# A change to a kernel

A Trainium2 kernel in raw Bass. Each change is traced through the code before it is run; then its result is given, and at the end why.

## The inputs

From the reference program:

~~~python
D_MODEL = 1024
BATCH = 1
SEQ = 1024
DEPTH = 1
CTX_LEN = 256
GRID_W = 64
CHUNK = 64
NORM_EPS = 1e-6
GDN_HEADS = 4
GDN_DK = 128
GDN_DV = 128
GDN_QKV = 3 * GDN_HEADS * GDN_DK
GLA_HEADS = 4
GLA_DK = 64
GLA_DV = 128
GLA_RANK = 16
GLA_NORMALIZER = 16.0
D_FF = 2816
SPLITS = (GDN_HEADS * GDN_DK, GDN_HEADS * GDN_DK, GDN_HEADS * GDN_DV, GDN_HEADS * GDN_DV,
          2 * GDN_HEADS, 2 * GDN_HEADS,
          GLA_HEADS * GLA_DK, GLA_HEADS * GLA_DK, GLA_HEADS * GLA_DV, GLA_HEADS * GLA_DV, 2 * GLA_RANK)
D_IN_PROJ = sum(SPLITS)
MIX_WIDTH = GDN_HEADS * GDN_DV + GLA_HEADS * GLA_DV
kernel_name = "hybrid_gdn_gla_prefix_dit"
_drawn_inputs = setup_inputs
def setup_inputs(seed: int = 0) -> dict:
    key = jax.random.key(seed)
    ks = jax.random.split(key, 24)
    n = jax.random.normal
    d = D_MODEL
    dt = jnp.exp(jax.random.uniform(ks[9], (DEPTH, 2, GDN_HEADS), minval=math.log(1e-3), maxval=math.log(0.1)))
    return {
        "x": n(ks[0], (BATCH, SEQ, d), jnp.float32),
        "c": n(ks[1], (BATCH, d), jnp.float32),
        "ctx": n(ks[2], (BATCH, CTX_LEN, d), jnp.float32),
        "c_ctx": n(ks[3], (d,), jnp.float32),
        "w_mod": n(ks[4], (DEPTH, d, 6 * d), jnp.float32) * d ** -0.5,
        "b_mod": n(ks[5], (DEPTH, 6 * d), jnp.float32) * 0.01,
        "norm1": 1.0 + 0.02 * n(ks[6], (DEPTH, d), jnp.float32),
        "w_in": n(ks[7], (DEPTH, d, D_IN_PROJ), jnp.float32) * d ** -0.5,
        "gdn_conv": n(ks[8], (DEPTH, 3, GDN_QKV), jnp.float32) * 3 ** -0.5,
        "gdn_a_log": jnp.log(jax.random.uniform(ks[10], (DEPTH, 2, GDN_HEADS), minval=1.0, maxval=16.0)),
        "gdn_dt_bias": dt + jnp.log(-jnp.expm1(-dt)),
        "gdn_norm": 1.0 + 0.02 * n(ks[11], (DEPTH, GDN_DV), jnp.float32),
        "gla_w_gk": n(ks[12], (DEPTH, 2, GLA_RANK, GLA_HEADS * GLA_DK), jnp.float32) * GLA_RANK ** -0.5,
        "gla_b_gk": 0.1 * n(ks[13], (DEPTH, 2, GLA_HEADS * GLA_DK), jnp.float32),
        "gla_norm": 1.0 + 0.02 * n(ks[14], (DEPTH, GLA_DV), jnp.float32),
        "w_out": n(ks[15], (DEPTH, MIX_WIDTH, d), jnp.float32) * MIX_WIDTH ** -0.5,
        "norm2": 1.0 + 0.02 * n(ks[16], (DEPTH, d), jnp.float32),
        "w_up": n(ks[17], (DEPTH, d, 2 * D_FF), jnp.float32) * d ** -0.5,
        "ffn_conv": n(ks[18], (DEPTH, 3, 3, 2 * D_FF), jnp.float32) / 3.0,
        "ffn_conv_b": 0.01 * n(ks[19], (DEPTH, 2 * D_FF), jnp.float32),
        "w_down": n(ks[20], (DEPTH, D_FF, d), jnp.float32) * D_FF ** -0.5,
        "final_norm": 1.0 + 0.02 * n(ks[21], (d,), jnp.float32),
    }
def setup_inputs(seed=0):
    import zlib
    import numpy as np
    out = dict(_drawn_inputs(seed))
    spreads = {}
    factors = {'b_mod': 3.04,
     'norm1': 3.637,
     'gdn_norm': 22.363,
     'gla_b_gk': 2.762,
     'gla_norm': 25.128,
     'norm2': 14.099,
     'ffn_conv_b': 31.667,
     'final_norm': 7.215}
    for name, (base, spread) in spreads.items():
        noise = np.random.default_rng([zlib.crc32(name.encode()), seed]).standard_normal(out[name].shape)
        drawn = base * np.exp(spread * noise) if base else spread * noise
        out[name] = __import__('jax').numpy.asarray(drawn.astype(out[name].dtype))
    for name, factor in factors.items():
        out[name] = (out[name] * factor).astype(out[name].dtype)
    return out
~~~

## The kernel

This version passes the check below. Parts that the changes do not touch are left out, as marked.

~~~python
from contextlib import ExitStack
import concourse.bass as bass
from concourse import mybir
F32 = mybir.dt.float32
F32R = mybir.dt.float32r
U8 = mybir.dt.uint8
BF16 = mybir.dt.bfloat16
ACT = mybir.ActivationFunctionType
ALU = mybir.AluOpType
AX_X = mybir.AxisListType.X
P = 128
D = 1024
# ... lines 13 to 16 left out
NL = LAT // P
NC = CTX // P
NT = NL + NC
# ... lines 20 to 46 left out
def steps(eng, first, n, body, unroll=2):
# ... lines 48 to 62 left out
def program(nc, x, c, ctx, c_ctx, w_mod, b_mod, norm1, w_in, gdn_conv, gdn_a_log, gdn_dt_bias, gdn_norm,
# ... lines 64 to 66 left out
    def place(name, shape, kb, dt=F32):
        return nc.alloc_sbuf_tensor_at(name, shape, dt, offset=BASE + int(kb * 1024))
    es = ExitStack()
    with es:
        sems = []
        def sem(name):
            sems.append(nc.alloc_semaphore(name))
            return sems[-1]
# ... lines 75 to 78 left out
        PS = es.enter_context(nc.psum_tensor("PS", [P, 8, 512], F32))
# ... lines 80 to 93 left out
        both = place("both", [P, LEVELS + 1, P], 4.75, U8)
# ... lines 95 to 204 left out
        with nc.Block() as block:
            @block.sync
            def _(sp):
# ... lines 208 to 211 left out
                def x_rows(q, t0, t1):
                    sp.dma_start(xt[:, t0:t1, :], x_tok.rearrange("(t p) n -> p t n", p=P)[:, t0:t1, :]).then_inc(s_xin[q], 16)
# ... lines 214 to 270 left out
            def _(g):
# ... lines 272 to 284 left out
                for dst, base, step in ((tri[:, 0, :], 0, 1), (tri[:, 1, :], 0, -1), (suf[:, 0, :], -1, -1), (suf[:, 1, :], -1, 1)):
                    g.affine_select(out=dst, in_=ones[:, :], compare_op=ALU.is_ge, fill=0.0, base=base,
                                    pattern=[[step, P]], channel_multiplier=-step).then_inc(s_cst, 1)
# ... lines 288 to 321 left out
            def _(pe):
# ... lines 323 to 407 left out
                def first(kind, b, turns):
# ... lines 409 to 420 left out
                first(0, 1, ()).then_inc(s_mm[0], 1)
# ... lines 422 to 424 left out
                first(1, 2, ()).then_inc(s_mm[1], 1)
# ... lines 426 to 442 left out
            def _(a):
# ... lines 444 to 448 left out
                a.sem_inc(s_hta, 2)
# ... lines 450 to 456 left out
                def root0(t0, t1):
                    a.wait_ge(s_xs, t1)
                    a.activation(rms[:, t0:t1], ssq[:, t0:t1], ACT.Sqrt, scale=1.0 / D, bias=epsc[:, :]).then_inc(s_xr, 1)
# ... lines 460 to 482 left out
                a.sem_inc(s_bank[0], 1)
                a.sem_inc(s_bank[1], 1)
# ... lines 485 to 529 left out
                for b, (t0, w) in enumerate(PARTS[1]):
                    a.wait_ge(s_lm_, b + 1)
                    a.activation(lrab[:, t0:t0 + w], PS[0:48, b, 0:w], ACT.Copy).then_inc(s_le, 1)
            @block.vector
            def _(v):
                v.sem_inc(s_htv, 2)
                v.wait_ge(s_sc, 2)
                for k in range(KT):
                    if k % 4 == 0:
                        v.wait_ge(s_wm[0][k // 4], 16)
                    for w in range(2):
                        if k:
                            v.wait_ge(s_mac, 2 * k - 1 + w)
                            v.scalar_tensor_tensor(out=mac[:, w, :], in0=wm[0][:, k, :], scalar=scol[:, k, w:w + 1], in1=mac[:, w, :],
                                                   op0=ALU.mult, op1=ALU.add).then_inc(s_mac, 1)
# ... lines 545 to 556 left out
                def normed(n, t0, t1):
                    v.wait_ge(s_xr, n)
                    v.reciprocal(rstd[:, t0:t1], rms[:, t0:t1]).then_inc(s_xi, 1)
# ... lines 560 to 574 left out
                v.tensor_tensor(mods[:, 0:2 * KT, :], PS[:, 6, 0:4 * KT].rearrange("p (a b) -> p a b", b=2),
                                bc(vcol[:, BMOD:BMOD + 2 * KT], 2), ALU.add).then_inc(s_mod, 1)
# ... lines 577 to 596 left out
                v.sem_inc(s_bank[2], 1)
# ... lines 598 to 605 left out
                def conv(kind, h):
# ... lines 607 to 609 left out
                    for j in (0, 2):
                        v.wait_ge(s_cs[kind], h * 3 + (1 if j == 0 else 2))
                        v.scalar_tensor_tensor(out=cv[kind][:, 0:n], in0=raw[kind][:, j:j + n], scalar=tap(j, kind, h),
                                               in1=cv[kind][:, 0:n], op0=ALU.mult, op1=ALU.add).then_inc(s_cs[kind], 1)
# ... lines 614 to 632 left out
                def part(i):
                    g_, kh = divmod(i, 2)
                    v.wait_ge(s_m2[i % 2], 16 * (i // 2) + 16)
                    for k in range(4):
                        kk = 4 * kh + k
                        if kk:
                            v.wait_ge(s_ma, 4 * i + k)
                            v.scalar_tensor_tensor(out=macc[:, g_, :], in0=wm2[i % 2][:, k, :], scalar=scol[:, kk, 0:1], in1=macc[:, g_, :],
                                                   op0=ALU.mult, op1=ALU.add).then_inc(s_ma, 1)
# ... lines 642 to 697 left out
        rows = place("rows", [2 * NT * H, 2, P], 180)
# ... lines 699 to 742 left out
        S = [place(f"S{d}", [P, HW], 51 + 2 * d) for d in range(2)]
# ... lines 744 to 784 left out
        with nc.Block() as block:
            @block.sync
            def _(sp):
# ... lines 788 to 807 left out
                def feed(b):
# ... lines 809 to 811 left out
                    if b == 1:
                        sp.wait_ge(s_um, UNIT[("D", 3, 2)] + 1)
# ... lines 814 to 828 left out
                sp.dma_start(gc_rows.rearrange("d m (h x) -> (d m h) x", h=H), rows[:, 0, :]).then_inc(s_rd, 16)
                sp.dma_start(nb_rows.rearrange("(q x) -> q x", x=P), rows[:, 1, :]).then_inc(s_rd, 16)
# ... lines 831 to 1108 left out
            def _(a):
# ... lines 1110 to 1138 left out
                def decay(j):
                    d, p = divmod(j, 2)
                    a.wait_ge(s_ue, UNIT[("D", j, 2)] + 1)
# ... lines 1142 to 1199 left out
                def whole(t, d):
                    r = slice(64 * d, 64 * d + 64)
                    a.wait_ge(s_p2[d], t + 1)
                    a.activation(heads(xt_of(t, d)[r, :])[:, :, 64 - 64 * d:128 - 64 * d],
                                 PS[r, 4 * d + 3, 256:512].rearrange("p (h x) -> p h x", h=H), ACT.Copy).then_inc(s_x2[d], 1)
# ... lines 1205 to 1217 left out
                def vcopy(t, d):
# ... lines 1219 to 1221 left out
                    a.activation(Vn[d][:, :], PS[:, 4 * d + 2, :], ACT.Copy).then_inc(s_vc[d], 1)
# ... lines 1223 to 1245 left out
            def _(g):
# ... lines 1247 to 1252 left out
                def mask(m):
                    u = m % 3
                    for d in range(2):
                        g.wait_ge(s_gr[u][d], 16 * (m // 3) + 16)
                        g.tensor_tensor(heads(GR[u][d][:, :]), heads(GR[u][d][:, :]),
                                        mneg[:, d, :].unsqueeze(1).to_broadcast([P, H, P]), ALU.add).then_inc(s_grp[d], 1)
                def turned(b):
# ... lines 1260 to 1263 left out
                    else:
                        g.wait_ge(s_um, UNIT[("D", 3, 2)] + 1)
# ... lines 1266 to 1296 left out
                def context_args(i):
# ... lines 1298 to 1300 left out
                    for d in range(2):
                        at_ = (NL + (i if d == 0 else NC - 1 - i)) * P
                        last = at_ + (P - 1 if d == 0 else 0)
                        g.tensor_tensor(KC[i][d][:, :, :], gP[:, d, :, last:last + 1].to_broadcast([P, 2, P]),
                                        gP[:, d, :, at_:at_ + P], ALU.subtract).then_inc(s_ca, 1)
# ... lines 1306 to 1321 left out
            def _(v):
# ... lines 1323 to 1325 left out
                v.tensor_scalar(mneg[:, :, :], tri[:, :, :], -1.0, 1e30, ALU.add, ALU.mult).then_inc(s_mn, 1)
                v.wait_ge(s_cm, 2)
                def decay(j):
# ... lines 1329 to 1331 left out
                    v.scalar_tensor_tensor(out=z, in0=z, scalar=0.0, in1=ga[:, :], op0=ALU.min, op1=ALU.subtract).then_inc(s_zs, 1)
                    v.wait_ge(s_zs, 2 * j + 1)
                    zv = z if d == 0 else gP[:, d, p, ::-1]
                    v.tensor_tensor_scan(zv, cmask[:, :], zv, 0.0, ALU.mult, ALU.add).then_inc(s_zs, 1)
# ... lines 1336 to 1349 left out
                def mask(m):
                    for d in range(2):
                        v.wait_ge(s_gr[m % 3][d], 16 * (m // 3) + 16)
                        v.tensor_tensor(heads(GR[m % 3][d][:, :]), heads(GR[m % 3][d][:, :]),
                                        mneg[:, d, :].unsqueeze(1).to_broadcast([P, H, P]), ALU.add).then_inc(s_grm[d], 1)
                def solve(b, between):
# ... lines 1356 to 1364 left out
                    for j in range(BLK - 1):
# ... lines 1366 to 1370 left out
                        v.tensor_tensor(so[b % 2][0:2 * n, j + 1:BLK, 0:w], so[b % 2][0:2 * n, j + 1:BLK, 0:w], blk[b % 2][0:2 * n, 0:r, 0:w],
                                        ALU.add).then_inc(s_sv, 1)
# ... lines 1373 to 1379 left out
                v.tensor_tensor(gtmp[:, 0, :, :], ab[:, :, 0:8], hbias[:, 0, :].unsqueeze(1).to_broadcast([P, NT, 8]),
                                ALU.add).then_inc(s_gd, 1)
                v.wait_ge(s_ga, 4)
                v.scalar_tensor_tensor(out=gtmp[:, 0, :, :], in0=gtmp[:, 0, :, :], scalar=0.0, in1=gtmp[:, 1, :, :],
                                       op0=ALU.max, op1=ALU.add).then_inc(s_cm, 1)
# ... lines 1385 to 1401 left out
                v.tensor_copy(rows[:, :, :], PS[0:2 * NT * H, 3, 256:512].rearrange("p (a x) -> p a x", a=2)).then_inc(s_rc, 1)
# ... lines 1403 to 1464 left out
                def out_add(t, d):
# ... lines 1466 to 1469 left out
                    else:
                        v.wait_ge(s_oa[1 - d], NL - i)
                        v.tensor_tensor(og[:, c, :], PS[:, 4 * d + 1, :], og[:, c, :], ALU.add).then_inc(s_oa[d], 1)
# ... lines 1473 to 1531 left out
        x1_dram = nc.dram_tensor("x1_spill", (LAT, D), F32, kind="Internal").ap()
        wolo = place("wolo", [P, KT, D], 15, F32R)
        wohi = place("wohi", [P, KT, D], 95, F32R)
# ... lines 1535 to 1541 left out
        xr = [place(f"xr{i}", [P, D], 127 + 4 * i) for i in range(2)]
        gy = place("gy", [P, D], 135)
        gbc = place("gbc", [P, D], 191)
        osq = place("osq", [P, 2 * H, P], 199)
        osq0 = place("osq0", [P, 2 * H, P], 86)
        xn2 = place("xn2", [P, D], 203)
# ... lines 1548 to 1564 left out
        mrow_dram = nc.dram_tensor("modulation_row", (4 * D,), F32, kind="Internal").ap()
# ... lines 1566 to 1572 left out
        s_5z, s_5rt, s_5ri, s_5n, s_5u = sem("x1_squares"), sem("x1_root"), sem("x1_rstd"), sem("x1_normed"), sem("x1_turned")
        s_5va, s_5vv = sem("h2_by_act"), sem("h2_by_dve")
        s_hh, s_hlp, s_hlv = sem("h2_high"), sem("h2_low_by_pool"), sem("h2_low_by_dve")
        s_6w = [[sem(f"w_up_in{k}{i}") for i in range(2)] for k in range(2)]
# ... lines 1577 to 1583 stand in the diff
        PRODUCTS7 = ("A11 B11", "A12 B21", "S2 T2", "S1 T1", "S3 T3", "S4 B22", "A22 T4")
        STEPS7 = len(PRODUCTS7) * KH
# ... lines 1586 to 1608 stand in the diff
        fsb = place("fsb", [P, NL], 207.0625)
        fea = place("fea", [P, NL], 207.125)
        frt = place("frt", [P, NL], 207.1875)
# ... lines 1612 to 1636 stand in the diff
        s_7s = sem("s1_s2_s4_s3_step")
        S2_FROM, S4_FROM, S3_FROM = KH, 2 * KH, 3 * KH
        s_7f, s_7p = sem("down_step_done"), sem("down_product_done")
        s_7b = [sem(f"down_token_tile_done{i}") for i in range(TT)]
        s_7p1, s_7q = sem("product_copied"), sem("down_banks_read")
        s_7g = sem("y00_y11_y01_gated")
        s_7xa = [sem(f"x1_added{i}") for i in range(3)]
        s_7m, s_7e, s_7fg = sem("bank_gated"), sem("y_second_done"), sem("y11_gained")
        s_7sq, s_7fe = sem("final_squares"), sem("first_means")
        s_7r, s_7i, s_7o, s_7o2 = sem("final_roots"), sem("final_rstd"), sem("final_by_dve"), sem("final_by_act")
# ... lines 1647 to 1662 left out
        with nc.Block() as block:
            @block.sync
            def _(sp):
# ... lines 1666 to 1704 left out
                for t in range(2, NL + 2):
                    if t + 1 < NL:
                        og_row(t + 1)
                    if t == 2:
# ... lines 1709 to 1711 left out
                        sp.dma_start(gbc[:, :], mrow_dram[0:D].rearrange("(o n) -> o n", o=1).to_broadcast([P, D])).then_inc(s_gbc, 16)
# ... lines 1713 to 1725 left out
                    for k in range(2):
                        sp.wait_ge(s_6m[k], f - 1)
                        sp.dma_start(wu[k][f % 2][:, :, :],
                                     wupv[:, :, f * P + k * FF:(f + 1) * P + k * FF]).then_inc(s_6w[k][f % 2], 16)
# ... lines 1730 to 1753 stand in the diff
                for i in range(2):
# ... lines 1755 to 1772 stand in the diff
                    sp.wait_ge(s_7o, 2 * t + 1)
                    store(t, 0, y00)
                    sp.wait_ge(s_7o, 2 * t + 2)
                    store(t, 1, y01)
                for t in range(TT, NL):
                    sp.wait_ge(s_7o2, t - TT + 1)
                    store(t, 1, y11)
                    sp.wait_ge(s_7o, TT + t + 1)
                    store(t, 0, y10)
                sp.wait_ge(s_out, 32 * NL)
            @block.gpsimd
            def _(g):
                g.sem_inc(s_lK, 1)
                g.sem_inc(s_lp, 1)
                def k_args(i):
                    for d in range(2):
# ... lines 1789 to 1792 left out
                        g.tensor_tensor(Ek[d][:, :, :], gP[:, d, :, at(last, 1)].to_broadcast([P, 2, P]),
                                        gP[:, d, :, at(at_, P)], ALU.subtract).then_inc(s_da[d], 1)
# ... lines 1795 to 1804 left out
                def body(i, t):
                    gf, gb, kk = (gP[:, 0, :, at(i * P, P)], gP[:, 1, :, at(i * P, P)], gk[:, :, at(i * P, P)])
                    for l in range(LEVELS + 1):
                        if l < LEVELS:
# ... lines 1809 to 1812 left out
                            g.tensor_tensor(e[:, :, :, 0, :], borders(gf, 0, m, nb), halves(gf, m)[:, :, :, 0, :], ALU.subtract)
                            g.tensor_tensor(e[:, :, :, 1, :], borders(gb, 1, m, nb), halves(gb, m)[:, :, :, 1, :],
                                            ALU.subtract).then_inc(s_lk, 1)
                        if l >= 1:
# ... lines 1817 to 1819 left out
                            elif i:
# ... lines 1821 to 1828 left out
                def low(f):
                    for k in range(2):
                        g.wait_ge(s_wh[k], f + 1)
                        g.tensor_tensor(wlo[k][f % 2][:, :, :], wu[k][f % 2][:, :, :], whi[k][f % 2][:, :, :],
                                        ALU.subtract).then_inc(s_wl[k], 1)
                def add(t):
                    g.wait_ge(s_xr[t % 2], 16 * (t // 2) + 16)
                    g.wait_ge(s_5x, t + 1)
                    g.tensor_tensor(xr[t % 2][:, :], xr[t % 2][:, :], gy[:, :], ALU.add).then_inc(s_5a, 1)
                def h2_low(t):
                    g.wait_ge(s_hh, t + 1)
                    g.tensor_tensor(h2lo[:, TORD[t], :, :], h2T[:, TORD[t], :, :], h2hi[:, TORD[t], :, :], ALU.subtract).then_inc(s_hlp, 1)
                for t in range(NL):
                    add(t)
# ... lines 1843 to 1845 left out
                        h2_low(t - 1)
                low(1)
                def gated(f):
# ... lines 1849 to 1857 stand in the diff
                    g.wait_ge(s_7h, s + 1)
# ... lines 1859 to 1868 stand in the diff
                                accum_op=ALU.add).then_inc(s_7xa[n], 16)
# ... lines 1870 to 1892 stand in the diff
                x1_added(1, y11, 1, 1)
                x1_added(2, y01, 0, 1)
                g.wait_ge(s_7n, 16)
                for t in range(TT):
                    g.wait_ge(s_7sq, TT + t + 1)
                    g.tensor_tensor(y11[:, t, :], y11[:, t, :], fng[:, HALF:D], ALU.mult).then_inc(s_7fg, 1)
            @block.tensor
            def _(pe):
# ... lines 1901 to 2070 left out
                def ready(s):
                    if s < HEAD7:
                        pe.wait_ge(s_7lp, s + 1)
                    else:
                        pe.wait_ge(s_7lv, low_made7(s))
                def part(s, t):
                    p, j, u = at7(s)
                    b = 4 * (p % 2) + t
                    fresh = p in (0, 1, 3) and j == 0
                    tok = slice(t * P, (t + 1) * P)
                    pe.matmul(PS[:, b, :], ahi7[u][:, tok], rhi7[u][:, :], start=fresh, stop=False, skip_group_check=True)
                    pe.matmul(PS[:, b, :], ahi7[u][:, tok], rlo7[u][:, :], start=False, stop=False, skip_group_check=True)
                    return pe.matmul(PS[:, b, :], alo7[u][:, tok], rhi7[u][:, :], start=False, stop=(j == KH - 1), skip_group_check=True)
                def banks_free(p, t):
                    if p < 2:
                        pe.wait_ge(s_6v[t // 2], FT - 1 + p)
                    elif p in (2, 4, 5):
                        pe.wait_ge(s_7p1, p // 2 if p < 5 else 3)
                    else:
                        pe.wait_ge(s_7q, p // 3)
                for s in range(STEPS7 - TAIL7):
                    p, j, u = at7(s)
                    ready(s)
                    for t in range(TT):
                        if j == 0:
                            banks_free(p, t)
                        mm = part(s, t)
                    mm.then_inc(s_7f, 1)
                    if j == KH - 1:
                        pe.sem_inc(s_7p, 1)
                for s in range(STEPS7 - TAIL7, STEPS7):
                    ready(s)
                for t in range(TT):
                    for s in range(STEPS7 - TAIL7, STEPS7):
                        mm = part(s, t)
                    mm.then_inc(s_7b[t], 1)
            @block.scalar
            def _(a):
# ... lines 2109 to 2113 left out
                def gate_copy(n, half):
                    a.wait_ge(s_m4, 2 * n + half + 1)
                    a.activation(sz[:, 4 * half:4 * half + 4, n, :], PS[:, 3, :].rearrange("p (t x) -> p t x", x=P), ACT.Copy).then_inc(s_c4, 1)
# ... lines 2117 to 2119 left out
                def k_copies(t):
                    a.wait_ge(s_t2[1], t + 1)
                    for d in range(2):
                        a.wait_ge(s_t2[d], t + 1)
                        a.activation(Kdt[d][:, :, :].rearrange("p a n -> p (a n)"), PS[:, 2, 2 * d * P:2 * (d + 1) * P], ACT.Copy).then_inc(s_kd2[d], 1)
# ... lines 2125 to 2151 left out
                def high(f):
                    for k in range(2):
                        a.wait_ge(s_6w[k][f % 2], 16 * (f // 2) + 16)
                        a.activation(whi[k][f % 2][:, :, :], wu[k][f % 2][:, :, :], ACT.Copy).then_inc(s_wh[k], 1)
# ... lines 2156 to 2176 left out
                def w_high(k):
                    a.wait_ge(s_wo[k], 16)
                    a.activation(wohi[:, k, :], wo[:, k, :], ACT.Copy).then_inc(s_woh, 1)
                def y_high(t):
# ... lines 2181 to 2183 left out
                    a.activation(yhi[t % 2][:, :, :], yT[t % 2][:, :, :], ACT.Copy).then_inc(s_5h, 1)
# ... lines 2185 to 2191 left out
                def h2_high(t):
                    a.wait_ge(s_5vv, t + 1)
                    a.wait_ge(s_5va, t + 1)
                    a.activation(h2hi[:, TORD[t], :, :], h2T[:, TORD[t], :, :], ACT.Copy).then_inc(s_hh, 1)
                def second(t):
# ... lines 2197 to 2201 left out
                    a.activation(rt2[:, :], ss2[:, :], ACT.Sqrt, scale=1.0 / D, bias=epsc[:, :]).then_inc(s_5rt, 1)
# ... lines 2203 to 2234 left out
                h2_high(NL - 2)
                second(NL - 1)
                h2_evac(NL - 1)
                h2_high(NL - 1)
# ... lines 2239 to 2258 stand in the diff
                        a.wait_ge(s_6g, KH + j + 1)
                    elif p == 2:
                        a.wait_ge(s_7s, S2_FROM + j + 1)
                    elif p == 4:
                        a.wait_ge(s_7s, S3_FROM + j + 1)
                    elif p == 5:
                        a.wait_ge(s_7s, S4_FROM + j + 1)
                    a.activation(ahi7[u][:, :], a_of(s), ACT.Copy).then_inc(s_7ah, 1)
# ... lines 2267 to 2269 left out
                def square(n, t, y, sums):
                    if n >= 2:
                        a.wait_ge(s_7sq, n - 1)
                    a.activation(sqj[n % 2][:, :], y[:, t % TT, :], ACT.Square, accum_out=sums[:, t:t + 1]).then_inc(s_7sq, 1)
                def root(t):
                    a.wait_ge(s_7fe, 1 + t // TT)
                    a.wait_ge(s_7sq, NL + t + 1)
                    a.activation(frt[:, t:t + 1], fsb[:, t:t + 1], ACT.Sqrt, scale=1.0 / D, bias=fea[:, t:t + 1]).then_inc(s_7r, 1)
# ... lines 2278 to 2286 left out
                centre(1, FT - 1)
                high7(2)
                silu(FT - 1)
                for s in range(3, STEPS7):
                    high7(s)
                    if s == KH + 3:
                        a.wait_ge(s_7p, 1)
                        a.activation(p1c[:, :, :], PS[:, 0:TT, :], ACT.Copy).then_inc(s_7p1, 1)
                    if s == 3 * KH + 3:
                        a.wait_ge(s_7p, 3)
                        a.activation(p16[:, :, :], PS[:, 0:TT, :], ACT.Copy).then_inc(s_7p1, 1)
                    if s == 4 * KH + 3:
# ... lines 2299 to 2313 stand in the diff
                    root(t)
                def scaled_y11(t):
                    a.wait_ge(s_7i, t + 1)
                    a.wait_ge(s_7fg, t - TT + 1)
                    a.activation(y11[:, t - TT, :], y11[:, t - TT, :], ACT.Copy, scale=frs[:, t:t + 1]).then_inc(s_7o2, 1)
                for t in range(TT, NL):
                    a.wait_ge(s_7e, t - TT + 1)
                    square(NL + t, t, y10, fsb)
# ... lines 2322 to 2326 left out
            def _(v):
                def reduced(t):
                    v.wait_ge(s_5q, t + 1)
                    v.tensor_reduce(oss[:, :], (osq if t else osq0)[:, :, :], AX_X, ALU.add).then_inc(s_5s, 1)
# ... lines 2331 to 2339 left out
                def q_args(l, at_):
                    gf, gb = gP[:, 0, :, at(at_, P)], gP[:, 1, :, at(at_, P)]
# ... lines 2342 to 2344 left out
                    v.tensor_tensor(e[:, :, :, 1, :], halves(gf, m)[:, :, :, 1, :], borders(gf, 0, m, nb), ALU.subtract)
                    v.tensor_tensor(e[:, :, :, 0, :], halves(gb, m)[:, :, :, 0, :], borders(gb, 1, m, nb),
                                    ALU.subtract).then_inc(s_lq, 1)
                def add_o(d, i, seed):
# ... lines 2349 to 2355 left out
                    else:
                        ad = v.tensor_tensor(o, PS[:, 4 + d, :], o, ALU.add)
# ... lines 2358 to 2441 left out
                def y_low(t):
                    v.wait_ge(s_5h, t + 1)
                    v.tensor_tensor(ylo[t % 2][:, :, :], yT[t % 2][:, :, :], yhi[t % 2][:, :, :], ALU.subtract).then_inc(s_5l, 1)
# ... lines 2445 to 2469 left out
                def w_low(half, k):
                    c = slice(half * 512, (half + 1) * 512)
                    v.wait_ge(s_woh, k + 1)
                    v.tensor_tensor(wolo[:, k, c], wo[:, k, c], wohi[:, k, c], ALU.subtract).then_inc(s_wolv[half], 1)
# ... lines 2474 to 2477 left out
                v.tensor_tensor(mrow8[:, :], PS[0:8, 5, :], bm8[:, :], ALU.add).then_inc(s_md, 1)
# ... lines 2479 to 2488 left out
                v.scalar_tensor_tensor(out=gain[:, 2 * KT:3 * KT], in0=mods[:, 4 * KT:5 * KT, 0], scalar=1.0,
                                       in1=vcol[:, NORM2:NORM2 + KT], op0=ALU.add, op1=ALU.mult).then_inc(s_mc, 1)
# ... lines 2491 to 2510 left out
                v.tensor_tensor(h2lo[:, NL - 1, :, :], h2T[:, NL - 1, :, :], h2hi[:, NL - 1, :, :], ALU.subtract).then_inc(s_hlv, 1)
                def taps(k, f):
# ... lines 2513 to 2516 left out
                    for n, j in enumerate(TAPS):
# ... lines 2518 to 2522 left out
                        tp = v.scalar_tensor_tensor(out=t_[:, r0:r1, c0:c1], in0=up[:, r0 + dr:r1 + dr, c0 + dc:c1 + dc],
                                                    scalar=tap_col(j, k, f), in1=t_[:, r0:r1, c0:c1],
                                                    op0=ALU.mult, op1=ALU.add)
                        tp.then_inc(s_6t[k] if n < len(TAPS) - 1 else s_6v[k], 1)
                for f in range(FT):
                    for k in range(2):
                        taps(k, f)
# ... lines 2530 to 2536 stand in the diff
                    return v.scalar_tensor_tensor(out=out, in0=first, scalar=-1.0, in1=second, op0=ALU.mult, op1=ALU.subtract)
                def s1_of(j):
                    if j == 0:
                        v.wait_ge(s_6g, FT)
                    v.tensor_tensor(tok_half(j, 1), tok_half(KH + j, 1), tok_half(j, 1), ALU.subtract).then_inc(s_7s, 1)
# ... lines 2542 to 2546 left out
                def s4_of(j):
                    v.wait_ge(s_7s, S2_FROM + j + 1)
                    v.wait_ge(s_7lv, low_made7(KH + j))
                    less(tok_half(KH + j, 0), tok_half(j, 0), tok_half(KH + j, 0)).then_inc(s_7s, 1)
                def s3_of(j):
                    v.wait_ge(s_7s, S4_FROM + j + 1)
                    v.wait_ge(s_7lv, low_made7(2 * KH + j))
                    less(tok_half(j, 0), tok_half(j, 0), tok_half(KH + j, 1)).then_inc(s_7s, 1)
                def gate_row(c):
                    return gb[c][:, :].unsqueeze(1).to_broadcast([P, TT, HALF])
                def gated_y(n, y, c):
                    v.tensor_tensor(y, y, gate_row(c), ALU.mult).then_inc(s_7g, 1)
                def sums_at(s):
                    n = s - 7
                    if 0 <= n < 4 * KH:
                        (s1_of, s2_of, s4_of, s3_of)[n // KH](n % KH)
                for s in range(HEAD7, STEPS7):
                    sums_at(s)
                    low7(s)
                    if s == 2 * KH + 3:
                        v.wait_ge(s_7p, 2)
                        v.wait_ge(s_7p1, 1)
                        v.tensor_tensor(y00[:, :, :], PS[:, TT:2 * TT, :], p1c[:, :, :], ALU.add).then_inc(s_7q, 1)
                    if s == 4 * KH + 8:
                        v.wait_ge(s_7c, 32)
                        v.wait_ge(s_7q, 1)
                        gated_y(0, y00[:, :, :], 0)
                    if s == 5 * KH + 3:
                        v.wait_ge(s_7p, 5)
                        v.wait_ge(s_7p1, 3)
                        less(y11, PS[:, 0:TT, :], p5c[:, :, :]).then_inc(s_7q, 1)
                    if s == 5 * KH + 5:
                        v.wait_ge(s_7q, 2)
                        gated_y(1, y11, 1)
                    if s == 6 * KH + 3:
                        v.wait_ge(s_7p, 6)
                        v.wait_ge(s_7p1, 3)
                        less(y01, PS[:, TT:2 * TT, :], p16[:, :, :]).then_inc(s_7q, 1)
                        v.wait_ge(s_7q, 3)
                        gated_y(2, y01, 1)
                def first_means(i):
                    tt = slice(i * TT, (i + 1) * TT)
                    v.wait_ge(s_7sq, TT * (i + 1))
                    v.tensor_scalar(fea[:, tt], fsa[:, tt], 1.0 / D, EPS, ALU.mult, ALU.add).then_inc(s_7fe, 1)
# ... lines 2591 to 2594 left out
                def finish(t, c, y):
                    v.scalar_tensor_tensor(out=y[:, t % TT, :], in0=y[:, t % TT, :], scalar=frs[:, t:t + 1],
                                           in1=fng[:, c * HALF:(c + 1) * HALF], op0=ALU.mult, op1=ALU.mult).then_inc(s_7o, 1)
                def second_half(t):
                    b = t - TT
                    v.wait_ge(s_7b[b], 1)
                    v.tensor_tensor(y10[:, b, :], PS[:, b, :], gb[0][:, :], ALU.mult).then_inc(s_7m, 1)
# ... lines 2602 to 2604 left out
                    v.tensor_tensor(y10[:, b, :], y10[:, b, :], xq[:, b, :], ALU.add).then_inc(s_7e, 1)
# ... lines 2606 to 2608 left out
                for t in range(TT):
                    rstd(t)
                    finish(t, 0, y00)
                    finish(t, 1, y01)
                for t in range(TT, NL):
                    second_half(t)
                    if t > TT:
                        rstd(t - 1)
                        finish(t - 1, 0, y10)
                rstd(NL - 1)
                finish(NL - 1, 0, y10)
_INS = ["x", "c", "ctx", "c_ctx", "w_mod", "b_mod", "norm1", "w_in", "gdn_conv", "gdn_a_log", "gdn_dt_bias", "gdn_norm",
        "gla_w_gk", "gla_b_gk", "gla_norm", "w_out", "norm2", "w_up", "ffn_conv", "ffn_conv_b", "w_down", "final_norm"]
def kernel(**inputs):
# ... lines 2623 to 2628 left out
    for name in _INS:
        a = _np.ascontiguousarray(inputs[name])
        arrays[f"in_{name}_dram"] = a
        args.append(nc.dram_tensor(f"in_{name}_dram", a.shape, _mybir.dt.from_np(a.dtype), kind="ExternalInput").ap())
# ... lines 2633 to 2636 left out
~~~

## The check

Each version is built for the chip and then run in the instruction-level simulator with its race detector on. The run must end, and the outputs must be finite and agree with the reference within bounds. A version can fail by a data race, a semaphore race, a deadlock, NaN or inf, wrong values, a read of memory that it has not written, or a refusal by the build. The simulator fills memory that was never written with NaN and refuses most reads of bytes that still belong to an earlier tile.

## Change 1, to the kernel above

~~~diff
--- before.py
+++ after.py
@@ -1577,7 +1577,7 @@
         s_6m, s_6c, s_6t, s_6v = two("up_product"), two("up_centre_tap"), two("up_tap_step"), two("up_taps_done")
         s_6s, s_6g = sem("up_silu"), sem("gated_product")
         s_wh, s_wl = [sem(f"w_up_high{k}") for k in range(2)], [sem(f"w_up_low{k}") for k in range(2)]
-        NB7 = 4
+        NB7 = 6
         HALF = LAT // 2
         TT = HALF // P
         KH = FT // 2
@@ -1586,23 +1586,23 @@
         GROUPS7 = ((0, 4), (4, 8), (8, KH))
         TAIL7 = 4
         HEAD7 = 6
-        STEP_AT = (175, 183, 15, 23)
+        STEP_AT = (175, 183, 15, 23, 143, 151)
         raw7 = [place(f"raw7{i}", [P, HALF], STEP_AT[i]) for i in range(NB7)]
         rlo7 = [place(f"rlo7{i}", [P, HALF], STEP_AT[i], F32R) for i in range(NB7)]
         rhi7 = [place(f"rhi7{i}", [P, HALF], STEP_AT[i] + 2, F32R) for i in range(NB7)]
         ahi7 = [place(f"ahi7{i}", [P, HALF], STEP_AT[i] + 4, F32R) for i in range(NB7)]
         alo7 = [place(f"alo7{i}", [P, HALF], STEP_AT[i] + 6, F32R) for i in range(NB7)]
-        t24 = place("t24", [P, KH, HALF], 63)
-        t13 = place("t13", [P, KH, HALF], 143)
-        p1c = place("p1c", [P, TT, HALF], 165)
-        p5c = place("p5c", [P, TT, HALF], 165)
+        T_ROWS = KH * P
+        tsum = [nc.dram_tensor(f"t{n}_sums", (T_ROWS, HALF), F32, kind="Internal").ap() for n in (2, 1, 3, 4)]
+        p1c = place("p1c", [P, TT, HALF], 71)
+        p5c = place("p5c", [P, TT, HALF], 71)
         p16 = place("p16", [P, TT, HALF], 199)
-        gb = [place(f"gate2_{c}", [P, HALF], (93, 173)[c]) for c in range(2)]
-        y00 = place("y00", [P, TT, HALF], 85)
+        gb = [place(f"gate2_{c}", [P, HALF], 167 + 2 * c) for c in range(2)]
+        y00 = place("y00", [P, TT, HALF], 63)
         a21v = place("a21v", [P, 2 * TT, 2, HALF], 31)
         y11, y01 = a21v[:, 0:TT, 1, :], a21v[:, TT:2 * TT, 1, :]
-        xq = place("xq", [P, TT, HALF], 143)
-        y10 = place("y10", [P, TT, HALF], 151)
+        xq = place("xq", [P, TT, HALF], 79)
+        y10 = place("y10", [P, TT, HALF], 87)
         fng = place("fng", [P, D], 159)
         sqj = [place(f"sqj{i}", [P, HALF], 163 + 2 * i) for i in range(2)]
         fsa = place("fsa", [P, NL], 207)
@@ -1612,25 +1612,17 @@
         frs = place("frs", [P, NL], 207.25)
         def at7(s):
             return s // KH, s % KH, s % NB7
-        def group7(j):
-            return 0 if j < 4 else 1 if j < 8 else 2
         def raw_loads7(s):
-            return 16 * sum(1 for q in range(s % NB7, s + 1, NB7) if q // KH in (0, 1, 5))
+            return 16 * (s // NB7 + 1)
         def tok_half(f, i):
             return act[f][:, i * HALF:(i + 1) * HALF]
         def a_of(s):
             p, j, u = at7(s)
             return tok_half(j + KH if p in (1, 5, 6) else j, 1 if p in (3, 6) else 0)
-        def b_of(s):
-            p, j, u = at7(s)
-            return t24[:, j, :] if p in (2, 6) else t13[:, j, :] if p in (3, 4) else raw7[u][:, :]
         def low_made7(s):
             return s - HEAD7 + 1
         s_7w = [sem(f"w_down_part_in{i}") for i in range(NB7)]
-        s_7rl = [sem(f"t2_first_in{g}") for g in range(3)]
-        s_7ra = [sem(f"t2_t4_added{g}") for g in range(3)]
-        s_7ql = [sem(f"t1_t3_first_in{g}") for g in range(3)]
-        s_7qa = [sem(f"t1_t3_added{g}") for g in range(3)]
+        s_7t = [sem(f"weight_sums_step{n}") for n in range(3)]
         s_7c, s_7n, s_7x = sem("gate2_spread"), sem("final_gain_in"), sem("x1_again_in")
         s_7h, s_7ah = sem("w_down_high"), sem("act_high")
         s_7lp, s_7lv = sem("down_low_by_pool"), sem("down_low_by_dve")
@@ -1730,24 +1722,24 @@
                 wd = w_down[0]
                 def b_block(k, c, j0, j1):
                     return wd[(k * KH + j0) * P:(k * KH + j1) * P, c * HALF:(c + 1) * HALF]
-                def b_tiles(k, c, g):
-                    return b_block(k, c, *GROUPS7[g]).rearrange("(j p) n -> p j n", p=P)
-                def t_first(tile, c, g, s):
-                    sp.dma_start(tile[:, GROUPS7[g][0]:GROUPS7[g][1], :], b_tiles(0, c, g)).then_inc(s, 16)
                 def step_in(s):
                     p, j, u = at7(s)
-                    if p not in (0, 1, 5):
-                        return
                     if s >= NB7:
                         sp.wait_ge(s_7f, s - NB7 + 1)
-                    k, c = ((0, 0), (1, 0), None, None, None, (1, 1))[p]
-                    sp.dma_start(raw7[u][:, :], b_block(k, c, j, j + 1)).then_inc(s_7w[u], 16)
+                    if p in (0, 1, 5):
+                        k, c = (0, 0) if p == 0 else (1, p // 5)
+                        sp.dma_start(raw7[u][:, :], b_block(k, c, j, j + 1)).then_inc(s_7w[u], 16)
+                    else:
+                        if s == 2 * KH:
+                            for n in range(3):
+                                sp.wait_ge(s_7t[n], 8 * 16)
+                        sp.dma_start(raw7[u][:, :], tsum[(2, 3, 4, 6).index(p)][j * P:(j + 1) * P, :]).then_inc(s_7w[u], 16)
                 sp.wait_ge(s_6m[1], FT - 1)
                 step_in(0)
                 step_in(1)
                 sp.wait_ge(s_6m[1], FT)
-                step_in(2)
-                step_in(3)
+                for s in range(2, NB7):
+                    step_in(s)
                 for c in range(2):
                     sp.dma_start(gb[c][:, :], mrow_dram[3 * D + c * HALF:3 * D + (c + 1) * HALF].rearrange("(o n) -> o n", o=1)
                                  .to_broadcast([P, HALF])).then_inc(s_7c, 16)
@@ -1755,18 +1747,10 @@
                     sp.wait_ge(s_x1s[i], 8 * NL)
                 for s in range(NB7, 2 * KH):
                     step_in(s)
-                    if s in (5, 7, 9):
-                        t_first(t24, 1, (s - 5) // 2, s_7rl[(s - 5) // 2])
-                    if s in (13, 15, 17):
-                        t_first(t13, 0, (s - 13) // 2, s_7ql[(s - 13) // 2])
-                for g in range(3):
-                    sp.wait_ge(s_7lv, low_made7(3 * KH + GROUPS7[g][1] - 1))
-                    t_first(t13, 1, g, s_7ql[g])
-                for s in range(5 * KH, 6 * KH):
-                    step_in(s)
-                sp.wait_ge(s_7lv, low_made7(5 * KH - 1))
                 sp.dma_start(fng[:, :], final_norm.rearrange("(o n) -> o n", o=1).to_broadcast([P, D])).then_inc(s_7n, 16)
                 sp.dma_start(xq[:, :, :], x1_dram.rearrange("(t p) n -> p t n", p=P)[:, TT:NL, 0:HALF]).then_inc(s_7x, 16)
+                for s in range(2 * KH, STEPS7):
+                    step_in(s)
                 def store(t, c, y):
                     sp.dma_start(out[0][t * P:(t + 1) * P, c * HALF:(c + 1) * HALF], y[:, t % TT, :]).then_inc(s_out, 16)
                 for t in range(TT):
@@ -1849,9 +1833,25 @@
                     g.wait_ge(s_6s, f + 1)
                     g.wait_ge(s_6v[1], f + 1)
                     g.tensor_tensor(act[f][:, :], act[f][:, :], acc[f % 2][:, :], ALU.mult).then_inc(s_6g, 1)
+                wd = w_down[0]
+                def weight_sums(step, n):
+                    rows = slice(GROUPS7[n][0] * P, GROUPS7[n][1] * P)
+                    upper, lower = wd[0:T_ROWS, :][rows, :], wd[T_ROWS:2 * T_ROWS, :][rows, :]
+                    b11, b12, b21, b22 = upper[:, 0:HALF], upper[:, HALF:D], lower[:, 0:HALF], lower[:, HALF:D]
+                    t2, t1, t3, t4 = [t[rows, :] for t in tsum]
+                    out, first = ((t1, b11), (t1, b12), (t3, b12), (t3, b22), (t2, t3), (t2, b11), (t4, t2), (t4, b21))[step]
+                    if step:
+                        g.wait_ge(s_7t[n], 16 * step)
+                    if step % 2:
+                        g.dma_start(out, first, accum_op=ALU.add).then_inc(s_7t[n], 16)
+                    else:
+                        g.dma_start(out, first).then_inc(s_7t[n], 16)
                 for f in range(FT - 1):
                     if f + 2 < FT:
                         low(f + 2)
+                    if f % 2 == 0 and f // 2 < 8:
+                        for n in range(3):
+                            weight_sums(f // 2, n)
                     gated(f)
                 def low7(s):
                     u = s % NB7
@@ -1859,10 +1859,6 @@
                     g.tensor_tensor(rlo7[u][:, :], raw7[u][:, :], rhi7[u][:, :], ALU.subtract)
                     g.wait_ge(s_7ah, s + 1)
                     g.tensor_tensor(alo7[u][:, :], a_of(s), ahi7[u][:, :], ALU.subtract).then_inc(s_7lp, 1)
-                def added(tile, k, c, n, s):
-                    j0, j1 = GROUPS7[n]
-                    g.dma_start(tile[:, j0:j1, :], w_down[0][(k * KH + j0) * P:(k * KH + j1) * P, c * HALF:(c + 1) * HALF]
-                                .rearrange("(j p) n -> p j n", p=P), accum_op=ALU.add).then_inc(s, 16)
                 def x1_added(n, y, i, c):
                     g.wait_ge(s_7g, n + 1)
                     g.dma_start(y, x1_dram.rearrange("(t p) n -> p t n", p=P)[:, TT * i:TT * (i + 1), c * HALF:(c + 1) * HALF],
@@ -1870,23 +1866,6 @@
                 for s in range(HEAD7):
                     low7(s)
                 gated(FT - 1)
-                for n in range(3):
-                    g.wait_ge(s_7rl[n], 16)
-                    added(t24, 1, 1, n, s_7ra[n])
-                for n in range(3):
-                    g.wait_ge(s_7ra[n], 16)
-                    added(t24, 0, 0, n, s_7ra[n])
-                for n in range(3):
-                    g.wait_ge(s_7ql[n], 16)
-                    added(t13, 0, 1, n, s_7qa[n])
-                for n in range(3):
-                    g.wait_ge(s_7ra[n], 32)
-                    g.wait_ge(s_7lv, low_made7(2 * KH + GROUPS7[n][1] - 1))
-                    added(t24, 1, 0, n, s_7ra[n])
-                for n in range(3):
-                    g.wait_ge(s_7qa[n], 16)
-                    g.wait_ge(s_7ql[n], 32)
-                    added(t13, 1, 1, n, s_7qa[n])
                 for i in range(2):
                     g.wait_ge(s_x1s[i], 8 * NL)
                 x1_added(0, y00[:, :, :], 0, 0)
@@ -2239,20 +2218,8 @@
                 high(1)
                 def high7(s):
                     p, j, u = at7(s)
-                    n = group7(j)
-                    if p in (0, 1, 5):
-                        a.wait_ge(s_7w[u], raw_loads7(s))
-                    else:
-                        a.wait_ge(s_7f, s - NB7 + 1)
-                        if p == 2:
-                            a.wait_ge(s_7ra[n], 32)
-                        elif p == 3:
-                            a.wait_ge(s_7qa[n], 16)
-                        elif p == 4:
-                            a.wait_ge(s_7qa[n], 32)
-                        else:
-                            a.wait_ge(s_7ra[n], 48)
-                    a.activation(rhi7[u][:, :], b_of(s), ACT.Copy).then_inc(s_7h, 1)
+                    a.wait_ge(s_7w[u], raw_loads7(s))
+                    a.activation(rhi7[u][:, :], raw7[u][:, :], ACT.Copy).then_inc(s_7h, 1)
                     if p == 0:
                         a.wait_ge(s_6g, j + 1)
                     elif p == 1:
@@ -2299,15 +2266,14 @@
                         a.wait_ge(s_7p, 4)
                         a.wait_ge(s_7q, 1)
                         a.activation(p5c[:, :, :], PS[:, TT:2 * TT, :], ACT.Copy).then_inc(s_7p1, 1)
-                    if s == 6 * KH + 1:
-                        a.wait_ge(s_7xa[0], 16)
-                        a.wait_ge(s_7q, 2)
-                        for t in range(TT):
-                            square(t, t, y00, fsa)
-                    if s == 6 * KH + 3:
-                        a.wait_ge(s_7xa[1], 16)
-                        for t in range(TT, NL):
-                            square(t, t, y11, fsa)
+                    if 5 * KH + 4 <= s < 5 * KH + 4 + TT:
+                        if s == 5 * KH + 4:
+                            a.wait_ge(s_7xa[0], 16)
+                        square(s - 5 * KH - 4, s - 5 * KH - 4, y00, fsa)
+                    if 6 * KH + 2 <= s < 6 * KH + 2 + TT:
+                        if s == 6 * KH + 2:
+                            a.wait_ge(s_7xa[1], 16)
+                        square(s - 6 * KH - 2 + TT, s - 6 * KH - 2 + TT, y11, fsa)
                 a.wait_ge(s_7xa[2], 16)
                 for t in range(TT):
                     square(NL + t, t, y01, fsb)
@@ -2530,7 +2496,7 @@
                 def low7(s):
                     u = s % NB7
                     v.wait_ge(s_7h, s + 1)
-                    v.tensor_tensor(rlo7[u][:, :], b_of(s), rhi7[u][:, :], ALU.subtract)
+                    v.tensor_tensor(rlo7[u][:, :], raw7[u][:, :], rhi7[u][:, :], ALU.subtract)
                     v.wait_ge(s_7ah, s + 1)
                     v.tensor_tensor(alo7[u][:, :], a_of(s), ahi7[u][:, :], ALU.subtract).then_inc(s_7lv, 1)
                 def less(out, first, second):
~~~

### Trace

1. The diff, hunk by hunk.
- `NB7` goes 4 to 6. New step slots sit at 143 and 151.
- `t24` and `t13` leave SBUF; four DRAM tensors `tsum` replace them.
- `p1c`, `p5c`, `gb`, `y00`, `xq`, `y10` move.
- `b_of`, `group7` and twelve semaphores go; three `s_7t` come. `raw_loads7` counts every step.
- SP loads `raw7` for all 77 steps; `fng` and `xq` load earlier.
- Pool builds the weight sums by DMA during the up phase and loses `added`.
- ACT `high7` waits only on `s_7w` before its copy into `rhi7`; the squares spread over steps.
- DVE `low7` reads `raw7`.

2. Sizes. D_FF 2816 gives FT = 22, KH = 11, STEPS7 = 77, HALF = 512, TT = 4. A `[P, HALF]` fp32 tile is 2 KiB. The new map is: y00 63-71, p1c/p5c 71-79, xq 79-87, y10 87-95, slots 143-151 and 151-159, fng 159-163, sqj 163-167, gb 167-171, old slots 175-191, p16 199-207. The only live pair sharing bytes is p1c and p5c. ACT writes p5c at s = 47 after `a.wait_ge(s_7q, 1)`, and that increment is the DVE add that read p1c.

3. Do the sums keep their values? T1: step 0 copies b11, step 1 adds b12. T3: b12, then b22. T2: step 4 copies t3, step 5 adds b11. T4: t2 plus b21. The removed code formed T2 = B12 + B22 + B11, T4 = T2 + B21, T1 = B11 + B12, T3 = B12 + B22. They match. `tsum` is listed as t2, t1, t3, t4, and `(2, 3, 4, 6).index(p)` selects T2, T1, T3, T4 for products 2, 3, 4, 6, as `PRODUCTS7` asks. Raw blocks: p = 1 gives (1, 0) = B21; p = 5 gives (1, 1) = B22.

4. Can a DRAM accumulate overtake the write before it? The Trainium skill, in its DMA page, says that neither queue nor engine orders dependent DMAs, and that an accumulating DMA must wait for the earlier one's semaphore. For group n, step k is issued after `g.wait_ge(s_7t[n], 16 * step)`. Step 1 waits for 16, step 4 for 64, step 7 for 112. Only one DMA per semaphore is in flight, so no partial counts mix. Groups cover rows 0-511, 512-1023 and 1024-1407, which are disjoint. Step 4 reads t3 rows of its own group, finished at 64. The accumulate is issued by GpSimd, the side the skill requires for it.

5. Are all eight steps issued, and do readers wait? The Pool loop has f = 0..20; even f from 0 to 14 gives steps 0..7. Each semaphore ends at 128. SP at s = 22 waits for `8 * 16` on all three, and every later tsum load follows on that sequencer. The DMAs depend on nothing in the up phase, so Pool only loses time there.

6. Ring reuse with six slots. Load s = 6 waits s_7f >= 1, so step 0's matmuls are done. Those waited through `ready` for the low parts, hence for the ACT reads of raw7[0]. In the middle, s = 33 waits 28. The last, s = 76, waits 71. PE increments s_7f for steps 0..72, so 73 is reached and the tail of four steps does not starve its loads: steps 73..76 occupy slots 1, 2, 3, 4, all distinct.

7. `high7` lost its `s_7f` wait. Is rhi7[u] overwritten under a matmul? ACT waits `16 * (s // NB7 + 1)`: s = 0 gives 16, s = 6 gives 32, s = 76 gives 208. Slot 4 gets loads 4, 10, ..., 76, thirteen of them, exactly 208. The load for s was issued after s_7f >= s - 5, so the slot's rhi, ahi, rlo and alo are covered through the load.

8. Pool still does `low7` for s = 0..5, one slot each, and DVE starts at 6 with slot 0. For s = 6, ACT needs load 6, which needs PE step 0, which needs Pool's s_7lp of 1. Pool meets step 5 before `gated(FT - 1)`; high7(5) asks only s_6g >= 6. s = 21 asks 22, which Pool gives after its head. No cycle arises.

9. Are slots 4 and 5 and the gates free when loaded? They are issued after `sp.wait_ge(s_6m[1], FT)`, whereas t13 used 143 only after s_7f >= 10 and p1c used 165-173 at ACT s = 14. The placements of `wu`, `whi`, `wlo`, `acc` and `h2` are left out. If 143-159 or 167-171 held weight tiles, the last up product closes it, since PE waits for high and low. If it held `acc`, the last taps and `gated(21)` would race. Old slots 175-191 were loaded at FT - 1 and the old gate at 173 right after FT, which fits a weight region, but the printed lines do not settle it.

10. xq at 79-87 and fng at 159 are issued after load 21, thus s_7f >= 16. That implies DVE low7(7) and its predecessor `s1_of(0)` with `v.wait_ge(s_6g, FT)`. All gating and taps are over, so both are safe whatever the up phase kept there. p1c at s = 14 has s_7p >= 1, eleven steps, which implies the same. y00 and y10 come later still.

11. In-place activation sums with ACT up to six steps ahead. Product 2 at 22 + j waits s_7s >= 12 + j; DVE makes that at s = 18 + j. Product 4 at 44 + j waits 34 + j, made at 40 + j. Product 5 at 55 + j waits 23 + j. Writers wait on s_7lv for the old readers, such as `low_made7(2 * KH + j)` in `s3_of`. Neither a deadlock nor a stale operand follows.

12. Squares. Steps 59..62 give n = 0..3 on y00 after s_7xa[0] = 16. Pool needs s_7g >= 1, from DVE at s = 52. The dropped s_7q >= 2 wait guarded sqj against p5c at 165; p5c is now at 71. Steps 68..71 give n = 4..7 on y11 after s_7xa[1], which needs DVE at s = 60. ACT has finished high7(68) by then, so DVE can reach 60. `first_means` finds 4 and 8, and n stays in order for the sqj waits.

13. Leftovers. `fng` no longer needs t13's end, because t13 is gone. The name `out` in `weight_sums` is local and does not touch the output stores. The copies are row slices of 2 KiB runs, at most 512 rows, far from any descriptor count named by the skill.

14. Weighing. Values, counts and reuse close. The riskiest new access is the load of raw7[4] and raw7[5] at 143-159 straight after `sp.wait_ge(s_6m[1], FT)`; that line closes it if the region held only matmul operands. Should it not, the failure would be a data race. The forecast is a pass.

Verdict before the run: it passes the check (chance of passing: 81 in 100).

### Result

The version failed with a data race.

~~~text
PsumBankConflict: PSUM bank conflict (core 0): Activation READ(PS) and the earlier PE WRITE(PS) both use PSUM bank 0, partitions 0-31, and nothing orders them: the earlier instruction is PE instruction #5129 and engine Activation is only synchronized with PE instructions through #5114.
Prior Instruction I-10333 :  PE Matmult out=[dt.float32@PS_set:[[4096, 128], [1, 512]]] in=[dt.float32r@rhi74_5642_set:[[512, 128], [1, 512]], dt.float32r@alo74_5654_set:[[512, 128], [1, 128]]] start_tensor_calc=False stop_tensor_calc=True tile_size=(128, 128) tile_position=(0, 0) 
Current Instruction I-12039 : ACT Activation wait:S[down_product_done]>=1 out=[dt.float32@p1c_5656_set:[[2048, 128], [1, 2048]]] in=[dt.float32@PS_set:[[4096, 128], [1, 2048]], 0, 1, 0] func=ActivationFunctionType.Copy  update:S[product_copied]++1
~~~

## Trying a fix

The Activation READ that fills `p1c` at s = 14 waits for `down_product_done` >= 1, yet PE matmul #5129 into bank 0 is unordered before it. `pe.sem_inc(s_7p, 1)` rides on no matmul, so it proves no completion. The real order came through the slot's load: `step_in(14)` waits for s_7f >= s - NB7 + 1, which was 11 = KH with four slots and is 9 with `NB7 = 6`. At 12 matmuls a step, #5114 closes step 8 and #5129 is the third of step 10. The same two-step shortfall hits s = 25, 36, 47, 58 and 69. Each bank read needs completed matmuls. Waiting there for `s_7f`, which the matmuls raise, at 11, 22, 33, 44, 55 and 66 supplies them and keeps six slots without stalling PE.

~~~diff
--- before.py
+++ after.py
@@ -2258,11 +2258,11 @@
                     high7(s)
                     if s == KH + 3:
-                        a.wait_ge(s_7p, 1)
+                        a.wait_ge(s_7f, KH)
                         a.activation(p1c[:, :, :], PS[:, 0:TT, :], ACT.Copy).then_inc(s_7p1, 1)
                     if s == 3 * KH + 3:
-                        a.wait_ge(s_7p, 3)
+                        a.wait_ge(s_7f, 3 * KH)
                         a.activation(p16[:, :, :], PS[:, 0:TT, :], ACT.Copy).then_inc(s_7p1, 1)
                     if s == 4 * KH + 3:
-                        a.wait_ge(s_7p, 4)
+                        a.wait_ge(s_7f, 4 * KH)
                         a.wait_ge(s_7q, 1)
                         a.activation(p5c[:, :, :], PS[:, TT:2 * TT, :], ACT.Copy).then_inc(s_7p1, 1)
@@ -2531,5 +2531,5 @@
                     low7(s)
                     if s == 2 * KH + 3:
-                        v.wait_ge(s_7p, 2)
+                        v.wait_ge(s_7f, 2 * KH)
                         v.wait_ge(s_7p1, 1)
                         v.tensor_tensor(y00[:, :, :], PS[:, TT:2 * TT, :], p1c[:, :, :], ALU.add).then_inc(s_7q, 1)
@@ -2539,5 +2539,5 @@
                         gated_y(0, y00[:, :, :], 0)
                     if s == 5 * KH + 3:
-                        v.wait_ge(s_7p, 5)
+                        v.wait_ge(s_7f, 5 * KH)
                         v.wait_ge(s_7p1, 3)
                         less(y11, PS[:, 0:TT, :], p5c[:, :, :]).then_inc(s_7q, 1)
@@ -2546,5 +2546,5 @@
                         gated_y(1, y11, 1)
                     if s == 6 * KH + 3:
-                        v.wait_ge(s_7p, 6)
+                        v.wait_ge(s_7f, 6 * KH)
                         v.wait_ge(s_7p1, 3)
                         less(y01, PS[:, TT:2 * TT, :], p16[:, :, :]).then_inc(s_7q, 1)
~~~

Each of the six bank reads now follows the completion of the last matmul of its product. `s_7f` reaches 73, above the largest wait of 66, and its increments all come from PE in order. At every wait ACT and DVE have already made the operands of the steps counted, so no cycle arises. The remaining risk is a later race from the moved tiles or a left-out user of the old ordering, which the first stop hid. Chance of passing: 87 in 100.

The patched version passed the check.

The pass confirms that completed matmuls were what the bank reads lacked; the patched version was not run on a chip. The patch cures the fault and keeps the six slots; the five later waits were not tested alone. The printed lines still raise `s_7p`, which no printed line waits for. The forecast's "ACT and DVE have already made" is too strong: at s = 14, DVE may still owe `low7(10)`, which needs nothing from `p1c`.

## Why change 1 failed

The PSUM page of the Trainium skill decides: a semaphore op runs on the sequencer, which waits only until prior instructions are dispatched, not until they complete. Before the change the ring wait, on an increment that a matmul carries, protected these lines. A chip is exposed too: the increment can fire with matmuls in flight, giving `PSUM_COLLISION` and wrong reads (not run).

The trace in hindsight. Step 10 went wrong: "p1c at s = 14 has s_7p >= 1, eleven steps" took a standalone increment for completion. Its memory conclusion survives by another route: load 14 waits for `s_7f` >= 9, and step 8 needs DVE's `low7(8)`, which comes after `v.wait_ge(s_6g, FT)`.

Step 6 computed the new ring waits at 6, 33 and 76 but not at the steps that read PSUM, where `s - NB7 + 1` had equalled exact multiples of KH. Step 7 tested the lost `s_7f` wait for slot reuse only, not for the PSUM reads behind it. Step 2 calls `p1c` and `p5c` the only live pair sharing bytes, yet `raw7[i]` and `rlo7[i]` also share theirs at `STEP_AT[i]`; `low7` subtracts in place there as before, so this did no harm.

The possible race at 143-159 and 167-171, left open in steps 9 and 14, did not show: the patched version keeps those placements and passes the check.

To carry over. When a buffer ring gets deeper, recompute at each PSUM read the completion count that the ring wait used to supply. Where the read's own wait is met by a standalone `sem_inc` after matmuls, with no drain and no PE wait on their completion in between, treat it as ordering nothing about their completion.
